# A change to a kernel

A Trainium2 kernel in raw Bass. Each change is traced through the code before it is run; then its result is given, and at the end why.

## The inputs

From the reference program:

~~~python
D_MODEL = 1024
BATCH = 1
SEQ = 1024
DEPTH = 2
DEC_BATCH = 8
DEC_SEQ = 16
PAST_LEN = 256
CHUNK = 64
HEAD_DIM = 64
D_MIX = D_MODEL
D_CONV = D_MIX // 4
CONV_WIDTH = 3
D_ATTN = D_MIX // 2
ATTN_HEADS = D_ATTN // HEAD_DIM
KV_HEADS = 2
GQA_GROUP = ATTN_HEADS // KV_HEADS
D_KV = KV_HEADS * HEAD_DIM
WINDOW = 128
WIN_CHUNKS = WINDOW // CHUNK
ROPE_DIM = HEAD_DIM // 4
ROPE_THETA = 500000.0
D_GMLP = D_MIX // 4
GMLP_HEADS = D_GMLP // HEAD_DIM
GMLP_CHUNK = 128
D_FF = 4 * D_MODEL
D_IN_PROJ = 3 * D_CONV + D_ATTN + 2 * D_KV + 2 * D_GMLP
EPS = 1e-6
kernel_name = "hymba_style_streaming_conv_swa_gmlp"
_drawn_inputs = setup_inputs
def setup_inputs(seed: int = 0) -> dict:
    key = jax.random.key(seed)
    ks = jax.random.split(key, 20)
    f32 = jnp.float32
    def nrm(k, shape, s):
        return jax.random.normal(k, shape, f32) * s
    w_buf = min(WINDOW, PAST_LEN)
    return {
        "x_prompt": nrm(ks[0], (BATCH, SEQ, D_MODEL), 1.0),
        "x_sample": nrm(ks[1], (DEC_BATCH, DEC_SEQ, D_MODEL), 1.0),
        "cache_conv": nrm(ks[2], (DEPTH, DEC_BATCH, CONV_WIDTH - 1, D_CONV), 1.0),
        "cache_k": nrm(ks[3], (DEPTH, DEC_BATCH, w_buf, KV_HEADS, HEAD_DIM), 1.0),
        "cache_v": nrm(ks[4], (DEPTH, DEC_BATCH, w_buf, KV_HEADS, HEAD_DIM), 1.0),
        "w_norm1": 1.0 + nrm(ks[5], (DEPTH, D_MODEL), 0.02),
        "w_in": nrm(ks[6], (DEPTH, D_MODEL, D_IN_PROJ), D_MODEL ** -0.5),
        "w_conv": nrm(ks[7], (DEPTH, CONV_WIDTH, D_CONV), CONV_WIDTH ** -0.5),
        "attn_sinks": nrm(ks[8], (DEPTH, ATTN_HEADS), 1.0),
        "gmlp_ln_g": 1.0 + nrm(ks[9], (DEPTH, D_GMLP), 0.02),
        "gmlp_ln_b": nrm(ks[10], (DEPTH, D_GMLP), 0.02),
        "w_spatial": nrm(ks[11], (DEPTH, GMLP_HEADS, GMLP_CHUNK, GMLP_CHUNK), GMLP_CHUNK ** -0.5),
        "b_spatial": 1.0 + nrm(ks[12], (DEPTH, GMLP_HEADS, GMLP_CHUNK), 0.1),
        "w_group_norm": 1.0 + nrm(ks[13], (DEPTH, D_MIX), 0.02),
        "w_out": nrm(ks[14], (DEPTH, D_MIX, D_MODEL), D_MIX ** -0.5),
        "w_norm2": 1.0 + nrm(ks[15], (DEPTH, D_MODEL), 0.02),
        "w_ff1": nrm(ks[16], (DEPTH, D_MODEL, D_FF), D_MODEL ** -0.5),
        "w_ff2": nrm(ks[17], (DEPTH, D_FF, D_MODEL), D_FF ** -0.5),
        "w_norm_final": 1.0 + nrm(ks[18], (D_MODEL,), 0.02),
    }
def setup_inputs(seed=0):
    import zlib
    import numpy as np
    out = dict(_drawn_inputs(seed))
    spreads = {}
    factors = {'attn_sinks': 6.944,
     'gmlp_ln_g': 21.339,
     'gmlp_ln_b': 20.396,
     'w_group_norm': 2.885,
     'w_norm2': 2.678,
     'w_norm_final': 24.488}
    for name, (base, spread) in spreads.items():
        noise = np.random.default_rng([zlib.crc32(name.encode()), seed]).standard_normal(out[name].shape)
        drawn = base * np.exp(spread * noise) if base else spread * noise
        out[name] = __import__('jax').numpy.asarray(drawn.astype(out[name].dtype))
    for name, factor in factors.items():
        out[name] = (out[name] * factor).astype(out[name].dtype)
    return out
~~~

## The kernel

This version passes the check below. Parts that the changes do not touch are left out, as marked.

~~~python
from contextlib import ExitStack
import numpy as np
import concourse.bass as bass
from concourse import mybir
F32 = mybir.dt.float32
F32R = mybir.dt.float32r
ALU = mybir.AluOpType
ACT = mybir.ActivationFunctionType
AX_X = mybir.AxisListType.X
P = 128
D = 1024
SEQ = 1024
DEPTH = 2
# ... lines 14 to 21 left out
ROPE = 16
# ... lines 23 to 25 left out
TS = T - 1
ROWS = T * P
KD = D // P
GROUPS = 3
GW = ROWS // GROUPS
FB = 16
# ... lines 32 to 35 left out
COL_CONV, COL_Q, COL_KVU, COL_VG = 0, 768, 1280, 1792
U_CONV, U_KVU, U_VG, U_Q, U_OUT, U_FF, U_END = 0, 16, 24, 32, 40, 56, 120
PAD_IDS = range(12, 16)
UNITS = U_END - len(PAD_IDS)
RAW = 4
# ... lines 41 to 50 stand in the diff
    whole, i = divmod(i, U_END)
    return whole * UNITS + i - len([p for p in PAD_IDS if p < i])
class Signal:
    def __init__(self, nc, ctx, name, plan, now, by=1, primed=None):
# ... lines 55 to 57 left out
        self.now, self.by, self.n, self.seen = now, by, 0, {}
# ... lines 59 to 66 left out
    def at(self, key):
        n = self.plan.get(key, self.by)
        return self.sem, self.now["l"] * self.plan.get("total", self.by) + n + self.base
# ... lines 70 to 72 left out
class Primed:
# ... lines 74 to 76 left out
    def count(self, n):
        return self.sem, n + 1
def program(nc, io, plan):
# ... lines 80 to 83 left out
    with ExitStack() as ctx:
        cursor = [16512]
        def place(name, shape, dt=F32, at=None):
            size = int(np.prod(shape[1:])) * 4
            if at is None:
                at = cursor[0]
                cursor[0] += (size + 15) // 16 * 16
            return nc.alloc_sbuf_tensor_at(name, shape, dt, offset=at, align_bytes=16)
        x = place("x", [P, T, D])
        hTh = place("hT_hi", [P, KD, ROWS], F32R)
# ... lines 94 to 102 stand in the diff
        yc = place("yc", [P, 2, ROWS], at=base_u + 18432)
        base_c = base_u + 27648
        aT = place("aT", [P, ROWS], at=base_c)
# ... lines 106 to 111 left out
        wh = place("w_hi", [P, 8, 512], F32R)
        wl = place("w_lo", [P, 8, 512], F32R)
        raw = place("w_raw", [P, RAW, 512])
        base_n = cursor[0]
# ... lines 116 to 125 left out
        kn = place("kn", [P, 2, P], at=base_n + 8192)
        vn = place("vn", [P, 2, 256], at=base_n + 9216)
        yg = place("yg", [P, 256], at=base_n + 11264)
# ... lines 129 to 150 stand in the diff
        vs = place("vs", [KEYS_S, DEC_BATCH, P], at=base_r + 2048)
# ... lines 152 to 154 left out
        sinb = place("sinb", [P, T, ROPE])
# ... lines 156 to 161 stand in the diff
        gcT = place("gcT", [P, 6])
# ... lines 163 to 182 left out
        es = place("es", [P, HEADS])
# ... lines 184 to 190 stand in the diff
            return Signal(nc, ctx, name, plan, now, by, primed)
        def plain(name):
            return ctx.enter_context(nc.semaphore(name))
# ... lines 194 to 198 left out
        w_hi_done = plain("w_hi_done")
        w_ready = Primed(nc, ctx, "w_ready", primed)
        w_used = Primed(nc, ctx, "w_used", primed)
# ... lines 202 to 215 stand in the diff
        g2_in = sig("g2_in", 16)
# ... lines 217 to 222 left out
        norm_T, norm_hi, norm_lo = sig("norm_T", primed=primed), sig("norm_hi"), sig("norm_lo")
# ... lines 224 to 245 left out
        def tile(t):
            return slice(t * P, (t + 1) * P)
        def side_index(n, t, grp):
            return (n * T + t) * 2 + grp
        def attn_index(n, t):
# ... lines 251 to 258 stand in the diff
            return ORDER[n % len(ORDER)]
        def sum_count(grp, which, j):
            return now["l"] * SUMS + (grp * 4 + which) * HALF + j + 1
        def pair_bank(n, p):
            return (6, 7, 4, 5, 0, 1)[(HALF * n + p) % 6]
# ... lines 264 to 274 left out
        def norm_banks(w, t):
            first = (0, 2)[t % 2] if w == 1 else (6, 4)[t % 2]
            return first, first + 1
        def ids_of_w1(b):
            return U_FF + 4 * b
        def load_x(engine, tiles):
            for t in tiles:
                src = x_prompt[0, tile(t), :] if t < TS else x_sample.rearrange("b s d -> (b s) d")
                engine.dma_start(x[:, t, :], src).then_inc(x_in[t], 16)
        @block.sync
        def _(sp):
# ... lines 286 to 302 left out
            def cols_unit(n, shift, ks, k0, c0):
                s = n % RAW
                dst = raw[:, s, :].rearrange("p (k e) -> p k e", k=4)
                unit(n, shift, dst, ks[bass.ds(k0, 4), :, bass.ds(c0, P)].rearrange("k p e -> p k e"))
            def w1_units(n, shift, f0):
# ... lines 308 to 328 stand in the diff
                    load(gN[:], w_norm1[bass.ds(l, 1), :].broadcast_to([P, D]), g1_in)
                for cb in range(6):
                    if cb == 4:
                        sp.wait_ge(*norm_T.at((1, TS)))
# ... lines 333 to 339 left out
                    col = COL_CONV + (cb % 3) * 256 + (cb // 3) * P
# ... lines 341 to 360 left out
                for part in range(2):
                    for n in range(2):
                        for j in range(4):
                            i = real(U_OUT + 8 * part + 4 * n + j)
                            cols = slice(n * 512, n * 512 + 512)
                            if part == 1:
                                src = w_out[bass.ds(l, 1), 256:768, cols].rearrange(
                                    "l (g h d) e -> h (l g) d e", g=2, h=G4)[j]
                            else:
                                src = out_rows[bass.ds(l * D + (0, 1, 6, 7)[j] * P, P), cols]
# ... lines 371 to 418 stand in the diff
                dst = y_prompt[0, tile(t), :] if t < TS else y_sample.rearrange("b s d -> (b s) d")
                sp.wait_ge(fin_y, k + 1)
                sp.dma_start(dst, xn[:, k % 2, :]).then_inc(fin_out[k % 2], 16)
            sp.wait_ge(fin_out[0], 16 * ((T + 1) // 2))
            sp.wait_ge(fin_out[1], 16 * (T // 2))
        @block.gpsimd
        def _(pool):
# ... lines 426 to 448 left out
            def next_powers(layers):
                for k, t in enumerate(final_order(layers)):
                    pool.wait_ge(next_ss, layers * T + k + 1)
                    here()
                    nc.gpsimd.tensor_scalar(ms[:, t:t + 1], ss[:, t:t + 1], 1.0 / D, EPS, ALU.mult,
                                            ALU.add).then_inc(next_ms, 1)
                    pool.wait_ge(next_ms, layers * T + k + 1)
                    nc.gpsimd.tensor_tensor(rs[:, t:t + 1], ms[:, t:t + 1], nhalf[:, 0:1], ALU.pow).then_inc(next_r, 1)
            next_powers(0)
            for l in range(DEPTH):
# ... lines 459 to 464 stand in the diff
                    load(gcT[:, c:c + 1], w_group[bass.ds(l, 1), c * P:(c + 1) * P].rearrange("l p -> p l"), layer_in)
# ... lines 466 to 505 left out
                here()
# ... lines 507 to 514 stand in the diff
            pool.wait_ge(*outs.at("last"))
        @block.scalar
        def _(act):
            def split(ids, cols=512):
                for i in ids:
                    l, n = now["l"], real(i)
                    act.wait_ge(raw_in[n % RAW], l * (16 * UNITS // RAW) + 16 * (n // RAW + 1))
                    act.wait_ge(*w_used.count(slot_free(i, l)))
                    if l > 0 and i < 8:
                        act.wait_ge(pair_done, l * PAIRS - (HALF if i < 4 else 0))
                    nc.scalar.activation(wh[:, i % 8, 0:cols], raw[:, n % RAW, 0:cols],
                                         ACT.Copy).then_inc(w_hi_done, 1)
# ... lines 527 to 534 left out
            def next_sum(layers, t):
                k = final_order(layers).index(t)
                if layers == 0:
# ... lines 538 to 545 stand in the diff
                    act.wait_ge(e_added, layers * 2 * FGROUPS)
                if layers > 0 or k >= 1:
                    act.wait_ge(next_ss, layers * T + k)
                nc.scalar.activation(squares[:], x[:, t, :], ACT.Square,
                                     accum_out=ss[:, t:t + 1]).then_inc(next_ss, 1)
            def norm_high(w, t):
                for h, bank in enumerate(norm_banks(w, t)):
                    act.wait_ge(*norm_T.at((w, t)))
                    nc.scalar.activation(hTh[:, 4 * h:4 * h + 4, tile(t)],
                                         ps[:, bank, :].rearrange("p (k n) -> p k n", k=4),
                                         ACT.Copy).then_inc(*norm_hi.tick((w, t, h)))
# ... lines 557 to 563 stand in the diff
                            act.wait_ge(h1_full, (l * CHUNKS + c) * (GROUPS - 1) + g + 1)
                        else:
                            act.wait_ge(*w_used.count(l * UNITS + real(ids_of_w1(c // 2) + 2 * (c % 2) + 2)))
                        nc.scalar.activation(q[:, s, g * GW:(g + 1) * GW], ps[:, banks[g], 0:GW],
                                             ACT.Relu).then_inc(relu_done.sem, 1)
                    if g >= 1:
                        act.wait_ge(*relu_done.count(cnt + h_count(c, g - 1)))
                        qv = q[:, s, (g - 1) * GW:g * GW]
# ... lines 572 to 614 stand in the diff
            def copy_part(n, p):
                grp = n // len(ORDER)
                act.wait_ge(pair_done, pair_count(n, p))
# ... lines 618 to 623 left out
            for l in range(DEPTH):
                now["l"] = l
# ... lines 626 to 632 stand in the diff
                    if t + ahead < T:
                        next_sum(l, t + ahead)
                split(range(4, 8))
# ... lines 636 to 770 left out
                for t in range(T + 2):
# ... lines 772 to 775 left out
                    if 2 <= t <= 5:
                        split([U_FF + t - 2])
# ... lines 778 to 793 stand in the diff
                        for p in range(HALF):
                            copy_part(n, p)
                    if kind == "P2":
# ... lines 797 to 804 left out
        def _(dve):
# ... lines 806 to 815 left out
            def split(ids, cols=512):
                for i in ids:
                    lo_unit(real(i), i % 8, now["l"] * UNITS + real(i) + 1, cols)
# ... lines 819 to 845 left out
            def conv_z(c):
# ... lines 847 to 853 left out
                for g in range(GROUPS):
# ... lines 855 to 859 left out
                    last = V.tensor_tensor(zT[:, 2 + g * GW:2 + g * GW + n], bank[:, 0:n],
                                           aT[:, g * GW:g * GW + n], ALU.mult)
                    if g == GROUPS - 1:
                        last = V.tensor_tensor(zs[:, :, 2:], bank[:, n:GW].rearrange("p (b q) -> p b q", b=DEC_BATCH),
# ... lines 864 to 926 left out
            def mixed_low(t):
                dve.wait_ge(*mix_hi.at(t))
                for k0, k1, src in ((0, 2, ycg[:]), (2, 6, yat[:]),
                                    (6, 8, u_sb[:, t, :].rearrange("p (c n) -> p c n", c=2))):
                    last = V.tensor_tensor(hTl[:, k0:k1, tile(t)], src, hTh[:, k0:k1, tile(t)].bitcast(F32),
# ... lines 932 to 947 left out
            def final_rows(k):
# ... lines 949 to 951 left out
                dve.wait_ge(next_r, DEPTH * T + k + 1)
                if k >= 2:
# ... lines 954 to 997 stand in the diff
                ins.then_inc(t_made, 1)
# ... lines 999 to 1015 stand in the diff
                                ALU.subtract).then_inc(z_lo_done, 1)
            def add_pair(n, p):
                kind, grp = kind_of(n), n // len(ORDER)
                dve.wait_ge(pair_done, pair_count(n, p))
# ... lines 1020 to 1036 left out
                elif kind == "P7":
                    link(V.tensor_tensor(part[p][:], bank, part[p][:], ALU.add))
                    rows = x[:, HALF + p, :].rearrange("p (n d) -> p n d", n=2)
# ... lines 1040 to 1051 left out
            for l in range(DEPTH):
# ... lines 1053 to 1168 left out
                for t in range(T + 2):
# ... lines 1170 to 1173 left out
                    if t >= 2:
# ... lines 1175 to 1197 stand in the diff
                        if kind == "P2" and j == 2:
                            z_low(grp, 2)
                            z_low(grp, 3)
# ... lines 1201 to 1209 stand in the diff
            for k in range(T):
                if k < HALF:
                    add_pair(STAGES - 1, k)
                final_rows(k)
        @block.tensor
        def _(pe):
            def product(out, sh, sl, mh, ml, first, last):
                pe.matmul(out, sh, mh, start=first, stop=False)
                pe.matmul(out, sh, ml, start=False, stop=False)
                return pe.matmul(out, sl, mh, start=False, stop=last)
# ... lines 1220 to 1346 left out
            def values(t):
# ... lines 1348 to 1362 left out
                else:
                    pe.wait_ge(*vs_in.at("last"))
                    for b in range(DEC_BATCH):
                        for g in range(2):
                            rows = slice(64 * g, 64 * g + 64)
# ... lines 1368 to 1398 left out
            def ff1(b, groups=range(GROUPS), chunks=(0, 1)):
                l = now["l"]
                for cc in chunks:
                    c = 2 * b + cc
                    for g in groups:
                        if c >= 2:
                            pe.wait_ge(*relu_done.count(l * CHUNKS * GROUPS + h_count(c - 2, g)))
                        ins = cols_by_rows(ps[:, 3 * cc + g, 0:GW], g, ids_of_w1(b) + 2 * cc)
                        if g < GROUPS - 1:
# ... lines 1408 to 1442 stand in the diff
                if p == HALF - 1:
                    eighth_rows(n)
                if p == 1 and kind == "P2":
                    z_rows(n // len(ORDER), (0, 1))
                r = HALF * n + p
                if r >= 6:
                    pe.wait_ge(x_added, pair_count(0, 0) + r - 6)
                else:
# ... lines 1451 to 1459 stand in the diff
            pe.wait_ge(const_set, 2)
            for l in range(DEPTH):
# ... lines 1462 to 1597 left out
    half = ROPE // 2
# ... lines 1599 to 1621 left out
~~~

## The check

Each version is built for the chip and then run in the instruction-level simulator with its race detector on. The run must end, and the outputs must be finite and agree with the reference within bounds. A version can fail by a data race, a semaphore race, a deadlock, NaN or inf, wrong values, a read of memory that it has not written, or a refusal by the build. The simulator fills memory that was never written with NaN and refuses most reads of bytes that still belong to an earlier tile.

## Change 1, to the kernel above

~~~diff
--- before.py
+++ after.py
@@ -41,10 +41,11 @@
 CHUNKS = 2 * FB
 HALF = 4
 ORDER = ("P1", "P2", "P5", "P6", "P3", "P7", "P4")
-PER_GROUP = 2 * HALF
-FGROUPS = CHUNKS // PER_GROUP
+FGROUPS = FB // HALF
 STAGES = FGROUPS * len(ORDER)
-OPS = 2 * HALF * STAGES
+OPS = HALF * STAGES
+ROW_OPS = ("P1", "P2", "P5", "P7", "P4", "P6", "P3")
+STORES = len(ROW_OPS) * FB
 PAIRS = HALF * STAGES
 SUMS = 4 * HALF * FGROUPS
 def real(i):
@@ -94,9 +95,7 @@
         hTl = place("hT_lo", [P, KD, ROWS], F32R)
         base_u = cursor[0]
         q = place("q", [P, 4, ROWS], at=base_u)
-        fh = [place("f_hi0", [P, HALF, 512], F32R, at=base_u + 18432), place("f_hi1", [P, HALF, 512], F32R, at=base_u)]
-        fl = [place("f_lo0", [P, HALF, 512], F32R, at=base_u + 26624),
-              place("f_lo1", [P, HALF, 512], F32R, at=base_u + 8192)]
+        row_op = place("row_op", [P, 4, 2, 512], F32R, at=base_u + 18432)
         u_sb = place("u_sb", [P, T, 256], at=base_u)
         kT = place("kT", [P, ROWS], at=base_u + 9216)
         v_sb = place("v_sb", [P, T, P], at=base_u + 13824)
@@ -129,22 +128,18 @@
         base_r = cursor[0]
         cursor[0] += 6144
         base_h = base_u - 2 * KD * ROWS * 4
-        a11 = place("a11", [P, HALF, 512], at=base_n)
-        b11 = place("b11", [P, HALF, 512], at=base_n + 8192)
-        b12 = place("b12", [P, HALF, 512], at=base_h)
-        b21 = place("b21", [P, HALF, 512], at=base_h + 8192)
-        b22 = place("b22", [P, HALF, 512], at=base_h + 16384)
-        a12 = place("a12", [P, HALF, 512], at=base_h + 24576)
-        a21 = place("a21", [P, HALF, 512], at=base_h + 32768)
-        a22 = place("a22", [P, HALF, 512], at=base_h + 40960)
-        e_raw = place("e_raw", [P, 2, HALF * P], at=base_h + 49152)
-        e_hi = place("e_hi", [P, 2, HALF, P], F32R, at=base_h + 53248)
-        e_lo = place("e_lo", [P, 2, HALF, P], F32R, at=base_h + 57344)
-        zh = place("z_hi", [P, 2, 512], F32R, at=base_h + 61440)
-        zl = place("z_lo", [P, 2, 512], F32R, at=base_h + 65536)
-        part = [place(f"part{p}", [P, 512], at=at)
-                for p, at in enumerate((base_h + 69632, base_h + 71680, base_u + 34816, base_n + 16384))]
-        sums = raw
+        ring = [place(f"ring{n}", [P, HALF, 2, 512], F32R, at=at)
+                for n, at in enumerate((base_n, base_h, base_h + 16384, base_u + 9216))]
+        b11 = raw
+        b12 = place("b12", [P, HALF, 512], at=base_h + 32768)
+        b21 = place("b21", [P, HALF, 512], at=base_h + 40960)
+        b22 = place("b22", [P, HALF, 512], at=base_h + 49152)
+        zh = place("z_hi", [P, 2, 512], F32R, at=base_h + 57344)
+        zl = place("z_lo", [P, 2, 512], F32R, at=base_h + 61440)
+        last_in = place("last_in", [P, HALF, 2, 2, P], F32R, at=base_h + 65536)
+        part = [place(f"part{p}", [P, 512], at=base_u + 2048 * p) for p in range(HALF)]
+        s_one = place("s_one", [P, 512], at=base_u + 34816)
+        s_two = place("s_two", [P, 512], at=base_n + 16384)
         kcT = place("kcT", [P, 512], at=base_r)
         wsT = place("wsT", [P, 4, P], at=base_r + 2048)
         wsS = place("wsS", [P, 4, P], at=base_r + 4096)
@@ -156,6 +151,7 @@
         base_l = cursor[0]
         lng = place("lng", [P, 256])
         lnb = place("lnb", [P, 256])
+        last_op = place("last_op", [P, 2, 2, P], F32R, at=base_l)
         ycg = place("ycg", [P, 2, P], at=base_l)
         vmix = place("vmix", [P, P], at=base_l + 1024)
         wcT = place("wcT", [P, 2, 3])
@@ -184,7 +180,8 @@
         den = place("den", [P, HEADS])
         assert cursor[0] <= 229344, cursor[0]
         ps = ctx.enter_context(nc.psum_tensor("ps", [P, 8, 512], F32))
-        ff_rows = nc.dram_tensor("ff_rows", [DEPTH, CHUNKS, P, ROWS], F32).ap()
+        ff_ops = nc.dram_tensor("ff_ops", [DEPTH, len(ROW_OPS), FB, P, 2, 512], F32R).ap()
+        ff_last = nc.dram_tensor("ff_last", [DEPTH, FB, P, 2, 2, P], F32R).ap()
         now = {"l": 0}
         primed = []
         def sig(name, by=1, primed=None):
@@ -202,14 +199,16 @@
         h1_full = plain("h1_full")
         relu_done = Primed(nc, ctx, "relu_done", primed)
         q_done = plain("q_done")
-        q_sent = [plain(f"q_sent{n}") for n in range(4)]
-        a_in = {name: plain(f"{name}_in") for name in ("a11", "a12", "a21", "a22", "b11", "b12", "b21", "b22")}
-        e_in = [plain(f"e_in{n}") for n in range(2)]
+        row_sums, row_hi, row_lo = plain("row_sums"), plain("row_hi"), plain("row_lo")
+        row_sent = [plain(f"row_sent{n}") for n in range(4)]
+        last_hi, last_lo, last_sent = plain("last_hi"), plain("last_lo"), plain("last_sent")
+        ring_in = [plain(f"ring_in{n}") for n in range(4)]
+        b_in = {name: plain(f"{name}_in") for name in ("b11", "b12", "b21", "b22")}
+        last_landed = plain("last_landed")
         op_hi, op_lo = plain("op_hi"), plain("op_lo")
-        e_hi_done, e_lo_done = plain("e_hi_done"), plain("e_lo_done")
         z_hi_done, z_lo_done, z_used = plain("z_hi_done"), plain("z_lo_done"), plain("z_used")
         part_set = plain("part_set")
-        s_made, t_made = plain("s_made"), plain("t_made")
+        t_made = plain("t_made")
         pair_done, x_added, e_added = plain("pair_done"), plain("x_added"), plain("e_added")
         layer_in = sig("layer_in", 16)
         g1_in = sig("g1_in", 16)
@@ -251,8 +250,16 @@
             return 4 * T + n * T + t
         def h_count(c, g):
             return c * GROUPS + g + 1
-        def op_count(n, j, side):
-            return now["l"] * OPS + 2 * (HALF * n + j) + side + 1
+        def op_count(n, j):
+            return now["l"] * OPS + HALF * n + j + 1
+        def row_count(b, k):
+            return now["l"] * STORES + len(ROW_OPS) * b + k + 1
+        def row_parts(b):
+            first, second = q[:, (2 * b) % 4, :], q[:, (2 * b + 1) % 4, :]
+            return {"P1": first[:, 0:512], "P2": second[:, 0:512], "P4": second[:, 512:SEQ], "P5": s_one[:],
+                    "P6": s_two[:], "P3": s_one[:], "P7": first[:, 512:SEQ]}
+        def ring_landed(n):
+            return ring_in[n % 4], 16 * (now["l"] * (STAGES // 4) + n // 4 + 1)
         def pair_count(n, p):
             return now["l"] * PAIRS + HALF * n + p + 1
         def kind_of(n):
@@ -308,21 +315,32 @@
                 for c in range(2):
                     for hk in range(2):
                         cols_unit(n + 2 * c + hk, shift, ff1_k, now["l"] * KD + 4 * hk, f0 + c * P)
-            def store_chunk(c):
-                sp.wait_ge(q_done, now["l"] * CHUNKS + c + 1)
-                sp.dma_start(ff_rows[now["l"], c], q[:, c % 4, :]).then_inc(q_sent[c % 4], 16)
+            def store_rows(b):
+                for k, name in enumerate(ROW_OPS):
+                    o = len(ROW_OPS) * b + k
+                    sp.wait_ge(row_lo, row_count(b, k))
+                    sp.dma_start(ff_ops[now["l"], k, b], row_op[:, o % 4]).then_inc(row_sent[o % 4], 16)
+                sp.wait_ge(last_lo, now["l"] * FB + b + 1)
+                sp.dma_start(ff_last[now["l"], b], last_op[:]).then_inc(last_sent, 16)
+            def rows_stored(grp):
+                for n in range(4):
+                    sp.wait_ge(row_sent[n], 16 * (now["l"] * (STORES // 4) + len(ROW_OPS) * (grp + 1)))
+                sp.wait_ge(last_sent, 16 * (now["l"] * FB + HALF * (grp + 1)))
             def load_w2(dst, name, grp, half, col):
-                c0 = grp * PER_GROUP + half * HALF
-                src = w_ff2[now["l"], c0 * P:(c0 + HALF) * P, col:col + 512].rearrange("(j p) e -> p j e", p=P)
-                sp.dma_start(dst[:], src).then_inc(a_in[name], 16)
-            def load_ff(dst, name, grp, half, row):
-                c0 = grp * PER_GROUP + half * HALF
-                src = ff_rows[now["l"], c0:c0 + HALF, :, row:row + 512].rearrange("j p n -> p j n")
-                sp.dma_start(dst[:], src).then_inc(a_in[name], 16)
-            def load_e(grp, half):
-                c0 = grp * PER_GROUP + half * HALF
-                src = ff_rows[now["l"], c0:c0 + HALF, :, SEQ:].rearrange("j p n -> p j n")
-                sp.dma_start(e_raw[:, half, :].rearrange("p (j n) -> p j n", j=HALF), src).then_inc(e_in[half], 16)
+                f0 = grp * HALF * 2 * P
+                rows = w_ff2[now["l"], f0:f0 + HALF * 2 * P, col:col + 512].rearrange("(j h p) e -> h p j e", h=2, p=P)
+                sp.dma_start(dst[:], rows[half]).then_inc(b_in[name], 16)
+            def load_ring(n):
+                grp = n // len(ORDER)
+                if n >= 4:
+                    sp.wait_ge(pair_done, pair_count(n - 4, HALF - 1))
+                src = ff_ops[now["l"], ROW_OPS.index(kind_of(n)), grp * HALF:(grp + 1) * HALF]
+                sp.dma_start(ring[n % 4][:].rearrange("p j h n -> p j (h n)"),
+                             src.rearrange("j p h n -> p j (h n)")).then_inc(ring_in[n % 4], 16)
+            def load_last(grp):
+                src = ff_last[now["l"], grp * HALF:(grp + 1) * HALF]
+                sp.dma_start(last_in[:].rearrange("p j h c n -> p j (h c n)"),
+                             src.rearrange("j p h c n -> p j (h c n)")).then_inc(last_landed, 16)
             for l in range(DEPTH):
                 now["l"] = l
                 if l == 0:
@@ -371,48 +389,44 @@
                             unit(i, 0, raw[:, i % RAW, :], src)
                 for b in range(FB):
                     w1_units(real(ids_of_w1(b)), 0, b * 2 * P)
-                    for c in range(2 * b - 4, 2 * b - 2):
-                        if c >= 0:
-                            store_chunk(c)
-                    if b == FB - 1:
-                        sp.wait_ge(*norm_T.at((2, TS)))
-                        load_w2(b11, "b11", 0, 0, 0)
-                        for s in range(4):
-                            sp.wait_ge(q_sent[s], l * 16 * (CHUNKS // 4) + 16 * 2)
-                        load_ff(a11, "a11", 0, 0, 0)
-                for c in range(2 * FB - 4, 2 * FB):
-                    store_chunk(c)
+                    if b >= 3:
+                        store_rows(b - 3)
+                store_rows(FB - 3)
+                sp.wait_ge(*norm_T.at((2, TS)))
+                sp.wait_ge(*w_ready.count((l + 1) * UNITS))
+                rows_stored(0)
+                load_w2(b11, "b11", 0, 0, 0)
+                load_ring(0)
+                store_rows(FB - 2)
                 sp.wait_ge(*w_used.count((l + 1) * UNITS))
-                sp.nop(nofuse=True)
-                load_e(0, 0)
                 load_w2(b21, "b21", 0, 1, 0)
-                load_ff(a12, "a12", 0, 1, 0)
+                load_ring(1)
+                load_last(0)
                 load_w2(b12, "b12", 0, 0, 512)
-                load_e(0, 1)
-                load_ff(a21, "a21", 0, 0, 512)
-                load_ff(a22, "a22", 0, 1, 512)
+                store_rows(FB - 1)
+                load_ring(2)
                 load_w2(b22, "b22", 0, 1, 512)
-                for grp in range(1, FGROUPS):
+                rows_stored(FGROUPS - 1)
+                load_ring(3)
+                for grp in range(FGROUPS):
                     m = grp * len(ORDER)
-                    for s in range(4):
-                        sp.wait_ge(q_sent[s], l * 16 * (CHUNKS // 4) + 16 * 2 * (grp + 1))
-                    sp.wait_ge(op_lo, op_count(m - 2, HALF - 1, 1))
-                    sp.wait_ge(t_made, sum_count(grp - 1, 3, HALF - 1))
-                    sp.wait_ge(pair_done, pair_count(m - 3, HALF - 1))
-                    load_ff(a11, "a11", grp, 0, 0)
-                    load_w2(b11, "b11", grp, 0, 0)
-                    load_e(grp, 0)
-                    load_ff(a12, "a12", grp, 1, 0)
-                    load_e(grp, 1)
-                    load_w2(b12, "b12", grp, 0, 512)
-                    load_ff(a21, "a21", grp, 0, 512)
-                    load_w2(b22, "b22", grp, 1, 512)
-                    sp.wait_ge(op_lo, op_count(m - 1, HALF - 1, 1))
-                    load_w2(b21, "b21", grp, 1, 0)
-                    load_ff(a22, "a22", grp, 1, 512)
+                    for n in range(m + 4, m + 4 + len(ORDER)):
+                        if n < STAGES:
+                            load_ring(n)
+                        if grp + 1 < FGROUPS and n == m + 8:
+                            sp.wait_ge(t_made, sum_count(grp, 3, HALF - 1))
+                            sp.wait_ge(op_lo, op_count(m + 3, HALF - 1))
+                            load_w2(b11, "b11", grp + 1, 0, 0)
+                            sp.wait_ge(op_lo, op_count(m + 5, HALF - 1))
+                            load_w2(b12, "b12", grp + 1, 0, 512)
+                            load_w2(b22, "b22", grp + 1, 1, 512)
+                            load_last(grp + 1)
+                        if grp + 1 < FGROUPS and n == m + 9:
+                            sp.wait_ge(op_lo, op_count(m + 6, HALF - 1))
+                            load_w2(b21, "b21", grp + 1, 1, 0)
                 if l + 1 < DEPTH:
                     sp.wait_ge(t_made, (l + 1) * SUMS)
-                    sp.wait_ge(op_lo, op_count(STAGES - 2, HALF - 1, 1))
+                    sp.wait_ge(pair_done, pair_count(STAGES - 4, HALF - 1))
                     now["l"] = l + 1
                     load(gN[:], w_norm1[bass.ds(l + 1, 1), :].broadcast_to([P, D]), g1_in)
             for k, t in enumerate(final_order(DEPTH)):
@@ -459,6 +473,8 @@
                 now["l"] = l
                 pool.wait_ge(*mix_lo.before(TS))
                 here()
+                if l > 0:
+                    pool.wait_ge(last_sent, 16 * l * FB)
                 for c in range(2):
                     load(wcT[:, c, :], w_conv[l, :, c * P:(c + 1) * P].rearrange("j p -> p j"),
                          layer_in)
@@ -507,8 +523,7 @@
                 load(gN[:], w_norm2[bass.ds(l, 1), :].broadcast_to([P, D]), g2_in)
                 powers()
                 if l == DEPTH - 1:
-                    pool.wait_ge(op_lo, op_count(STAGES - 2, HALF - 1, 1))
-                    pool.wait_ge(t_made, (l + 1) * SUMS)
+                    pool.wait_ge(pair_done, pair_count(STAGES - 4, HALF - 1))
                     pool.dma_start(gN[:], w_final.rearrange("(a d) -> a d", a=1).broadcast_to([P, D])).then_inc(fin_in, 16)
                 next_powers(l + 1)
             pool.wait_ge(*conv_sent.at("last"))
@@ -538,8 +553,7 @@
                     act.wait_ge(x_in[t], 16)
                 elif t < HALF:
                     act.wait_ge(x_added, (layers - 1) * PAIRS + HALF * (STAGES - 3) + t + 1)
-                    act.wait_ge(t_made, layers * SUMS)
-                    act.wait_ge(op_lo, layers * OPS - 2 * HALF)
+                    act.wait_ge(pair_done, layers * PAIRS - 3 * HALF)
                 elif t < TS:
                     act.wait_ge(x_added, (layers - 1) * PAIRS + HALF * (STAGES - 1) + t - HALF + 1)
                 else:
@@ -557,7 +571,12 @@
             def relu_sq(c):
                 l, s, banks = now["l"], c % 4, (3 * (c % 2), 3 * (c % 2) + 1, 3 * (c % 2) + 2)
                 cnt = l * CHUNKS * GROUPS
-                act.wait_ge(q_sent[s], 16 * (l * (CHUNKS // 4) + c // 4))
+                if c >= 4:
+                    act.wait_ge(row_lo, row_count(c // 2 - 2, len(ROW_OPS) - 1))
+                    act.wait_ge(last_lo, l * FB + c // 2 - 1)
+                elif l > 0:
+                    act.wait_ge(x_added, l * PAIRS)
+                    act.wait_ge(pair_done, l * PAIRS)
                 for g in range(GROUPS + 1):
                     if g < GROUPS:
                         if g < GROUPS - 1:
@@ -572,43 +591,37 @@
                         sq = nc.scalar.activation(qv, qv, ACT.Square)
                         if g == GROUPS:
                             sq.then_inc(q_done, 1)
-            def op_sources(n):
-                kind, grp, l = kind_of(n), n // len(ORDER), now["l"]
-                landed = 16 * (l * FGROUPS + grp + 1)
-                made = (l * FGROUPS + grp) * 4 * HALF
-                w = {"P1": (b11, a_in["b11"], landed, 0), "P2": (b21, a_in["b21"], landed, 0),
-                     "P3": (b22, a_in["b22"], landed, 0), "P4": (b21, t_made, sum_count(grp, 3, 0), 1),
-                     "P5": (b11, t_made, sum_count(grp, 0, 0), 1), "P6": (b11, t_made, sum_count(grp, 1, 0), 1),
-                     "P7": (b12, t_made, sum_count(grp, 2, 0), 1)}[kind]
-                f = {"P1": (a11, a_in["a11"], landed, 0), "P2": (a12, a_in["a12"], landed, 0),
-                     "P4": (a22, a_in["a22"], landed, 0), "P5": (sums, s_made, made + 1, 1),
-                     "P6": (sums, s_made, made + HALF + 1, 1), "P3": (sums, s_made, made + 2 * HALF + 1, 1),
-                     "P7": (a21, s_made, made + 3 * HALF + 1, 1)}[kind]
-                return w, f
+            def rows_high(b, ks):
+                l = now["l"]
+                parts = row_parts(b)
+                for k in ks:
+                    o, name = len(ROW_OPS) * b + k, ROW_OPS[k]
+                    act.wait_ge(row_sent[o % 4], 16 * (l * (STORES // 4) + o // 4))
+                    act.wait_ge(row_sums, (l * FB + b) * 4 + {"P5": 1, "P7": 2, "P6": 3, "P3": 4}.get(name, 0))
+                    act.wait_ge(q_done, l * CHUNKS + 2 * b + 2)
+                    nc.scalar.activation(row_op[:, o % 4, 0, :], parts[name], ACT.Copy).then_inc(row_hi, 1)
+            def last_high(b):
+                act.wait_ge(last_sent, 16 * (now["l"] * FB + b))
+                act.wait_ge(q_done, now["l"] * CHUNKS + 2 * b + 2)
+                first = (2 * b) % 4
+                nc.scalar.activation(last_op[:, 0], q[:, first:first + 2, SEQ:], ACT.Copy).then_inc(last_hi, 1)
             def op_high(n):
-                half = n % 2
+                half, kind, grp, l = n % 2, kind_of(n), n // len(ORDER), now["l"]
                 if n >= 2:
                     act.wait_ge(pair_done, pair_count(n - 2, HALF - 1))
                 elif n == 0:
                     act.wait_ge(*released(ids_of_w1(FB - 1) - 1))
                 else:
                     act.wait_ge(*released(ids_of_w1(FB - 1) + 3))
-                    for s in range(4):
-                        act.wait_ge(q_sent[s], 16 * (now["l"] + 1) * (CHUNKS // 4))
-                (w, w_sem, w_n, w_by), (f, f_sem, f_n, f_by) = op_sources(n)
+                w = {"P1": b11, "P2": b21, "P3": b22, "P4": b21, "P5": b11, "P6": b11, "P7": b12}[kind]
                 for j in range(HALF):
-                    act.wait_ge(w_sem, w_n + w_by * j)
+                    if kind in ("P1", "P2", "P3"):
+                        act.wait_ge(b_in[{"P1": "b11", "P2": "b21", "P3": "b22"}[kind]], 16 * (l * FGROUPS + grp + 1))
+                    else:
+                        act.wait_ge(t_made, sum_count(grp, ("P5", "P6", "P7", "P4").index(kind), j))
                     nc.scalar.activation(wh[:, HALF * half + j, :], w[:, j, :], ACT.Copy).then_inc(op_hi, 1)
-                    act.wait_ge(f_sem, f_n + f_by * j)
-                    nc.scalar.activation(fh[half][:, j, :], f[:, j, :], ACT.Copy).then_inc(op_hi, 1)
-            def e_high(grp, half):
-                act.wait_ge(e_in[half], 16 * (now["l"] * FGROUPS + grp + 1))
-                if grp > 0:
-                    act.wait_ge(pair_done, pair_count(grp * len(ORDER) - 3, HALF - 1))
-                nc.scalar.activation(e_hi[:, half], e_raw[:, half, :].rearrange("p (j n) -> p j n", j=HALF),
-                                     ACT.Copy).then_inc(e_hi_done, 1)
             def z_high(grp, js):
-                act.wait_ge(a_in["b12"], 16 * (now["l"] * FGROUPS + grp + 1))
+                act.wait_ge(b_in["b12"], 16 * (now["l"] * FGROUPS + grp + 1))
                 act.wait_ge(z_used, 2 * (now["l"] * FGROUPS + grp) + js[0] // 2)
                 for j in js:
                     nc.scalar.activation(zh[:, j % 2, :], b12[:, j, :], ACT.Copy).then_inc(z_hi_done, 1)
@@ -626,7 +639,7 @@
                 ahead = AHEAD if l == 0 else HALF
                 if l > 0:
                     act.wait_ge(op_lo, l * OPS)
-                    act.wait_ge(pair_done, l * PAIRS - 2 * HALF)
+                    act.wait_ge(pair_done, l * PAIRS - HALF)
                 for t in range(T):
                     split(first_splits(t))
                     norm_high(1, t)
@@ -778,16 +791,19 @@
                 for b in range(FB):
                     if b + 1 < FB:
                         split(range(ids_of_w1(b + 1), ids_of_w1(b + 1) + 4))
-                    else:
+                    if b >= 1:
+                        rows_high(b - 1, range(0, 4))
+                    relu_sq(2 * b)
+                    if b >= 1:
+                        rows_high(b - 1, range(4, 7))
+                        last_high(b - 1)
+                    if b == FB - 1:
                         op_high(0)
-                    relu_sq(2 * b)
                     relu_sq(2 * b + 1)
+                rows_high(FB - 1, range(7))
+                last_high(FB - 1)
                 for n in range(STAGES - 1):
                     kind, grp = kind_of(n), n // len(ORDER)
-                    if kind == "P1":
-                        e_high(grp, 0)
-                    if kind == "P2":
-                        e_high(grp, 1)
                     op_high(n + 1)
                     if kind == "P1":
                         z_high(grp, (0, 1))
@@ -954,44 +970,62 @@
                     dve.wait_ge(fin_out[k % 2], 16 * (k // 2))
                 V.scalar_tensor_tensor(xn[:, k % 2, :], x[:, t, :], rs[:, t:t + 1], gN[:], ALU.mult,
                                        ALU.mult).then_inc(fin_y, 1)
-            def row_sum(n, j):
-                kind, grp, l = kind_of(n), n // len(ORDER), now["l"]
-                landed = 16 * (l * FGROUPS + grp + 1)
-                made = (l * FGROUPS + grp) * 4 * HALF
-                if kind == "P5":
-                    dve.wait_ge(a_in["a21"], landed)
-                    dve.wait_ge(a_in["a22"], landed)
-                    if grp > 0:
-                        dve.wait_ge(op_lo, op_count(n - 5, j, 1))
-                    ins = V.tensor_tensor(sums[:, j, :], a21[:, j, :], a22[:, j, :], ALU.add)
-                elif kind == "P6":
-                    dve.wait_ge(op_lo, op_count(n - 1, j, 1))
-                    ins = V.tensor_tensor(sums[:, j, :], sums[:, j, :], a11[:, j, :], ALU.subtract)
-                elif kind == "P3":
-                    dve.wait_ge(op_lo, op_count(n - 1, j, 1))
-                    ins = V.tensor_tensor(sums[:, j, :], a12[:, j, :], sums[:, j, :], ALU.subtract)
-                elif kind == "P7":
-                    dve.wait_ge(s_made, made + j + 1)
-                    ins = V.tensor_tensor(a21[:, j, :], a11[:, j, :], a21[:, j, :], ALU.subtract)
+            def rows_sum(b, which):
+                l = now["l"]
+                first, second = q[:, (2 * b) % 4, :], q[:, (2 * b + 1) % 4, :]
+                done = (l * FB + b) * 4
+                if which == 1:
+                    dve.wait_ge(q_done, l * CHUNKS + 2 * b + 2)
+                    if b > 0:
+                        dve.wait_ge(row_lo, row_count(b - 1, 6))
+                    ins = V.tensor_tensor(s_one[:], first[:, 512:SEQ], second[:, 512:SEQ], ALU.add)
+                elif which == 2:
+                    dve.wait_ge(row_sums, done + 1)
+                    ins = V.tensor_tensor(first[:, 512:SEQ], first[:, 0:512], first[:, 512:SEQ], ALU.subtract)
+                elif which == 3:
+                    dve.wait_ge(row_sums, done + 1)
+                    ins = V.tensor_tensor(s_two[:], s_one[:], first[:, 0:512], ALU.subtract)
                 else:
-                    return
-                ins.then_inc(s_made, 1)
+                    dve.wait_ge(row_sums, done + 3)
+                    dve.wait_ge(row_lo, row_count(b, ROW_OPS.index("P5")))
+                    ins = V.tensor_tensor(s_one[:], second[:, 0:512], s_two[:], ALU.subtract)
+                ins.then_inc(row_sums, 1)
+            def rows_low(b, ks):
+                parts = row_parts(b)
+                for k in ks:
+                    o = len(ROW_OPS) * b + k
+                    dve.wait_ge(row_hi, row_count(b, k))
+                    V.tensor_tensor(row_op[:, o % 4, 1, :], parts[ROW_OPS[k]], row_op[:, o % 4, 0, :].bitcast(F32),
+                                    ALU.subtract).then_inc(row_lo, 1)
+            def last_low(b):
+                dve.wait_ge(last_hi, now["l"] * FB + b + 1)
+                first = (2 * b) % 4
+                V.tensor_tensor(last_op[:, 1], q[:, first:first + 2, SEQ:], last_op[:, 0].bitcast(F32),
+                                ALU.subtract).then_inc(last_lo, 1)
+            def rows_low_all(b):
+                for which in (1, 2, 3):
+                    rows_sum(b, which)
+                rows_low(b, range(0, 3))
+                rows_sum(b, 4)
+                rows_low(b, range(3, 7))
+                last_low(b)
             def column_sum(n, j):
                 kind, grp, l = kind_of(n), n // len(ORDER), now["l"]
                 landed = 16 * (l * FGROUPS + grp + 1)
                 if kind == "P5":
-                    dve.wait_ge(a_in["b12"], landed)
-                    dve.wait_ge(op_lo, op_count(n - 2, j, 0))
+                    dve.wait_ge(b_in["b12"], landed)
+                    dve.wait_ge(op_lo, op_count(n - 2, j))
                     ins = V.tensor_tensor(b11[:, j, :], b12[:, j, :], b11[:, j, :], ALU.subtract)
                 elif kind == "P6":
-                    dve.wait_ge(a_in["b22"], landed)
-                    dve.wait_ge(op_lo, op_count(n - 1, j, 0))
+                    dve.wait_ge(b_in["b22"], landed)
+                    dve.wait_ge(op_lo, op_count(n - 1, j))
                     ins = V.tensor_tensor(b11[:, j, :], b22[:, j, :], b11[:, j, :], ALU.subtract)
                 elif kind == "P7":
                     dve.wait_ge(z_lo_done, (l * FGROUPS + grp) * HALF + j + 1)
                     ins = V.tensor_tensor(b12[:, j, :], b22[:, j, :], b12[:, j, :], ALU.subtract)
                 elif kind == "P4":
                     dve.wait_ge(t_made, sum_count(grp, 1, j))
+                    dve.wait_ge(op_lo, op_count(n - 5, j))
                     ins = V.tensor_tensor(b21[:, j, :], b21[:, j, :], b11[:, j, :], ALU.subtract)
                 else:
                     return
@@ -999,17 +1033,9 @@
             def op_low(n, j):
                 half, kind = n % 2, kind_of(n)
                 w = {"P1": b11, "P2": b21, "P3": b22, "P4": b21, "P5": b11, "P6": b11, "P7": b12}[kind]
-                f = {"P1": a11, "P2": a12, "P4": a22, "P5": sums, "P6": sums, "P3": sums, "P7": a21}[kind]
-                dve.wait_ge(op_hi, op_count(n, j, 0))
+                dve.wait_ge(op_hi, op_count(n, j))
                 V.tensor_tensor(wl[:, HALF * half + j, :], w[:, j, :], wh[:, HALF * half + j, :].bitcast(F32),
                                 ALU.subtract).then_inc(op_lo, 1)
-                dve.wait_ge(op_hi, op_count(n, j, 1))
-                V.tensor_tensor(fl[half][:, j, :], f[:, j, :], fh[half][:, j, :].bitcast(F32),
-                                ALU.subtract).then_inc(op_lo, 1)
-            def e_low(grp, half):
-                dve.wait_ge(e_hi_done, 2 * (now["l"] * FGROUPS + grp) + half + 1)
-                V.tensor_tensor(e_lo[:, half], e_raw[:, half, :].rearrange("p (j n) -> p j n", j=HALF),
-                                e_hi[:, half].bitcast(F32), ALU.subtract).then_inc(e_lo_done, 1)
             def z_low(grp, j):
                 dve.wait_ge(z_hi_done, (now["l"] * FGROUPS + grp) * HALF + j + 1)
                 V.tensor_tensor(zl[:, j % 2, :], b12[:, j, :], zh[:, j % 2, :].bitcast(F32),
@@ -1175,23 +1201,27 @@
                         norm_low(2, t - 2)
                     if 2 <= t <= 5:
                         split([U_FF + t - 2])
-                for b in range(1, FB):
-                    split(range(ids_of_w1(b), ids_of_w1(b) + 4))
+                for b in range(1, FB + 1):
+                    if b < FB:
+                        split(range(ids_of_w1(b), ids_of_w1(b) + 4))
+                        if b >= 2:
+                            rows_low_all(b - 2)
+                    else:
+                        rows_low_all(FB - 2)
                 for j in range(HALF):
                     op_low(0, j)
+                rows_low_all(FB - 1)
                 for n in range(STAGES - 1):
                     kind, grp = kind_of(n), n // len(ORDER)
-                    if kind == "P1":
-                        e_low(grp, 0)
-                    if kind == "P2":
-                        e_low(grp, 1)
-                    if n == 0:
-                        column_sum(1, 0)
-                        row_sum(1, 0)
+                    if kind in ("P2", "P5"):
+                        column_sum(n + 1, 0)
                     for j in range(HALF):
-                        if j + 1 < HALF:
+                        if kind in ("P2", "P5") and j + 1 < HALF:
                             column_sum(n + 1, j + 1)
-                            row_sum(n + 1, j + 1)
+                        if kind == "P6":
+                            column_sum(n + 2, j)
+                        if kind == "P3":
+                            column_sum(n + 2, j)
                         op_low(n + 1, j)
                         if j >= 1:
                             add_pair(n, j - 1)
@@ -1201,9 +1231,6 @@
                     if kind == "P1":
                         z_low(grp, 0)
                         z_low(grp, 1)
-                    if n + 2 < STAGES:
-                        column_sum(n + 2, 0)
-                        row_sum(n + 2, 0)
                     add_pair(n, HALF - 1)
                     if kind in ("P2", "P3"):
                         add_eighth(grp, 0 if kind == "P2" else 1)
@@ -1408,35 +1435,33 @@
                             ins.then_inc(h1_full, 1)
             def z_rows(grp, js):
                 if js[0] == 0:
-                    pe.wait_ge(e_lo_done, 2 * (now["l"] * FGROUPS + grp) + 1)
                     if grp > 0:
                         pe.wait_ge(e_added, 2 * (now["l"] * FGROUPS + grp))
                 for j in js:
                     pe.wait_ge(z_lo_done, (now["l"] * FGROUPS + grp) * HALF + j + 1)
-                    ins = product(ps[:, 3, :], e_hi[:, 0, j, :], e_lo[:, 0, j, :], zh[:, j % 2, :], zl[:, j % 2, :],
+                    ins = product(ps[:, 3, :], last_in[:, j, 0, 0, :], last_in[:, j, 1, 0, :], zh[:, j % 2, :], zl[:, j % 2, :],
                                   j == 0, False)
                 ins.then_inc(z_used, 1)
             def eighth_rows(n):
                 kind, grp, half = kind_of(n), n // len(ORDER), n % 2
                 done = 2 * (now["l"] * FGROUPS + grp)
                 if kind == "P1":
-                    pe.wait_ge(e_lo_done, done + 1)
+                    pe.wait_ge(last_landed, 16 * (now["l"] * FGROUPS + grp + 1))
                     if grp > 0:
                         pe.wait_ge(e_added, done - 1)
                     for j in range(HALF):
                         s = HALF * half + j
-                        product(ps[:, 2, :], e_hi[:, 0, j, :], e_lo[:, 0, j, :], wh[:, s, :], wl[:, s, :], j == 0, False)
+                        product(ps[:, 2, :], last_in[:, j, 0, 0, :], last_in[:, j, 1, 0, :], wh[:, s, :], wl[:, s, :], j == 0, False)
                 if kind == "P2":
-                    pe.wait_ge(e_lo_done, done + 2)
                     for j in range(HALF):
                         s = HALF * half + j
-                        product(ps[:, 2, :], e_hi[:, 1, j, :], e_lo[:, 1, j, :], wh[:, s, :], wl[:, s, :], False,
+                        product(ps[:, 2, :], last_in[:, j, 0, 1, :], last_in[:, j, 1, 1, :], wh[:, s, :], wl[:, s, :], False,
                                 j == HALF - 1)
                     z_rows(grp, (2, 3))
                 if kind == "P3":
                     for j in range(HALF):
                         s = HALF * half + j
-                        product(ps[:, 3, :], e_hi[:, 1, j, :], e_lo[:, 1, j, :], wh[:, s, :], wl[:, s, :], False,
+                        product(ps[:, 3, :], last_in[:, j, 0, 1, :], last_in[:, j, 1, 1, :], wh[:, s, :], wl[:, s, :], False,
                                 j == HALF - 1)
             def pair_product(n, p):
                 kind, half = kind_of(n), n % 2
@@ -1451,9 +1476,12 @@
                     pe.wait_ge(*relu_done.count((now["l"] + 1) * CHUNKS * GROUPS))
                 for j in range(HALF):
                     if p == 0:
-                        pe.wait_ge(op_lo, op_count(n, j, 1))
+                        if j == 0:
+                            pe.wait_ge(*ring_landed(n))
+                        pe.wait_ge(op_lo, op_count(n, j))
                     s = HALF * half + j
-                    ins = product(ps[:, pair_bank(n, p), :], fh[half][:, j, tile(p)], fl[half][:, j, tile(p)],
+                    f = ring[n % 4]
+                    ins = product(ps[:, pair_bank(n, p), :], f[:, j, 0, tile(p)], f[:, j, 1, tile(p)],
                                   wh[:, s, :], wl[:, s, :], j == 0, j == HALF - 1)
                 ins.then_inc(pair_done, 1)
             pe.wait_ge(ident_set, 2)
~~~

### Trace

1. The diff, hunk by hunk.
 - Constants: `OPS = HALF * STAGES`, new `ROW_OPS` and `STORES`. FGROUPS = 16/4 = 4, STAGES = 28, OPS = 112, STORES = 112.
 - SBUF: the f_hi/f_lo, a11..a22 and e tiles go. `row_op`, four `ring` tiles, `last_in`, `s_one`, `s_two` and `last_op` come in, `b11 = raw`, and `part` moves to base_u.
 - DRAM: `ff_rows` (F32) becomes `ff_ops` and `ff_last` in F32R.
 - Semaphores: row_sums/row_hi/row_lo/row_sent, last_hi/last_lo/last_sent, ring_in, b_in and last_landed replace q_sent, a_in, e_in, the e_hi/e_lo pair and s_made.
 - SP: `store_rows`, `rows_stored`, `load_ring` and `load_last`, with a new group loop.
 - Pool: a `last_sent` wait, and changed gN waits.
 - ACT: `relu_sq` waits, `rows_high`, `last_high`, and a shorter `op_high`.
 - DVE: `rows_sum`, `rows_low`, `last_low`, and `column_sum` placement.
 - PE: operands come from `ring` and `last_in`.

2. Bytes. hT_hi and hT_lo take 8*1152*4 = 36864 each, so base_h = base_u - 73728. ring1 is 0..16384 from base_h, ring2 to 32768, b12 to 40960, b21 to 49152, b22 to 57344, zh to 61440, zl to 65536, and last_in (4*2*2*128*4 = 8192) to 73728, ending exactly at base_u. From base_u: q 0..18432, row_op 18432..34816, s_one to 36864, part 0..8192, ring3 9216..25600. From base_n: ring0 0..16384, s_two to 18432. The cursor does not grow. The overlaps to test are ring3 with q slots 2 and 3 and row_op, and part with q slots 0 and 1.

3. Does ring3 load over live data? `load_ring(3)` follows `rows_stored(FGROUPS - 1)`, which needs row_sent = 16*(28l+28) on each slot and all last_sent. Every store follows row_lo, so the reads of q and row_op are over. part0 is first written by ACT's copy_part(0, 0), which waits for pair_done of pair_product(0, 0), hence for op_lo of op_low(0, j), which DVE makes after rows_low_all(14). That call's row_hi and last_hi waits cover ACT's reads of slots 0 and 1, and b=15 uses slots 2 and 3.

4. Row operand pipeline, b=0. ACT at its trip 1 fills slots 0..3 with P1, P2, P5, P7. P5 needs row_sums 1, from DVE after split(2). k=4 needs row_sent[0] = 16, the store SP issues after w1_units(3). Those raw slots free with DVE's split(2), whose high halves ACT wrote at the start of trip 1, so there is no cycle. At middle trip b, `relu_sq(2b)` waits for row_lo of b-2, which DVE makes after split(b).

5. Last trip: is op_high(0) before relu_sq(31) a deadlock? It needs b11. SP reaches that load after store_rows(13), w_ready and rows_stored(0), none of which needs relu_sq(31). rows_high(14, 4..6) needs store (14,0), issued right after ring0's load. SP's later w_used wait needs ff1(15), whose banks wait for relu 28 and 29. No circle appears.

6. DMA semaphores: can two stores fill one count? Store o+4 needs row_lo, hence row_hi, hence ACT's row_sent wait for store o, so there is one in flight per semaphore. last_sent is chained the same way, and ring_in[n%4] through pair_done(n-4). Counts per layer are 28 on each row_sent and 7 on each ring_in, matching `STORES // 4` and `STAGES // 4`.

7. Sums. S1 = A21 + A22, S2 = S1 - A11, S3 = A11 - A21, S4 = A12 - S2. `rows_sum` writes these, and s_one is rewritten only after row_lo of P5. w_ff2's `(j h p)` split pairs chunk 2b with half 0, as the row operands do.

8. Column sums. P5 waits for op_lo of P1, P6 for P5, P7 for z_lo_done, P4 for op_lo of P2. The t_made order is P5, P6, P7, P4, as `sum_count` assumes. Reloads: b11 follows t_made of P4's sum, b12 and b22 follow op_lo of P7, b21 follows op_lo of P4. last_in reloads after load_ring(m+8), hence after pair_done of P3, its last reader.

9. Layer end. gN over ring0 waits for pair_done of stage 24, ring0's last user (24 % 4 = 0). norm_high needs stage 26, which covers ring1 and ring2. lng over last_op waits for last_sent. The rest of the base_n tiles and the pool's cache stores lie in lines left out.

10. Is each new DMA legal on its queue? Both kinds are issued by SP, which is hardware descriptor generation. `sp.dma_start(ff_ops[now["l"], k, b], row_op[:, o % 4])` has an F32R source and an F32R destination, since `ff_ops` is declared `F32R` and `row_op` is placed as `F32R`. `load_ring` goes from F32R DRAM into F32R `ring`, and `ff_last`, `last_op` and `last_in` are F32R too. The equal dtypes look like a plain copy. The Trainium skill, in "DMA: Bandwidth & Descriptors", says that a float32r source is read as float32, so a float32r destination always counts as a cast. It adds that a cast during DMA belongs to the GpSimd queue alone, enforced at build time.

11. Does any printed line turn these views into F32? `.bitcast(F32)` stands on DVE inputs such as `row_op[:, o % 4, 0, :].bitcast(F32)`, but not in `store_rows`, `load_ring` or `load_last`; their rearranges keep the dtype. The code before stored `q` (F32) to `ff_rows` (F32) and loaded F32 tiles such as a11 and e_raw. F32R tiles were made by ACT and DVE writes, so the changed lines bring in the first printed DMAs with an F32R destination. All three new functions hit the rule.

12. Remaining operands. `last_op[:, 0]` and `q[:, first:first+2, SEQ:]` are both [P, 2, 128], and first is 0 or 2. PE takes F32R on both sides from `ring` and `last_in`. These are legal.

13. Weighing. Slots, counts and queue orders close on the printed lines. The DMAs into F32R destinations from SP break a build-time rule on every schedule, before anything is simulated. The forecast is a refusal by the build; the doubt left is whether the builder treats equal F32R dtypes as a plain copy.

Verdict before the run: the build refuses it (chance of passing: 22 in 100).

### Result

The version was refused by the build.

~~~text
ValueError: only gpsimd can initiate dmas that cast (dtypes that differ, or float32r to float32r), but attempted to cast in_=AP(tensor=SBTensorHandle(name='row_op_53', shape=VecI64([128, 4, 2, 512]), dtype=dt.float32r, base_partition=0, manual_sbuf_range=(145536, 161920), manual_base_name='row_op', donated_from=None), offset=0, ap=[[4096, 128], [512, 2], [1, 512]], const_val=None, runtime_checks=(), dep_tracking_offset=None) to out=AP(tensor=DRamTensorHandle(name='ff_ops', shape=VecI64([2, 7, 16, 128, 2, 512]), dtype=dt.float32r, base_partition=0, manual_sbuf_range=None, manual_base_name=None, donated_from=None), offset=0, ap=[[1024, 128], [512, 2], [1, 512]], const_val=None, runtime_checks=(), dep_tracking_offset=None)
  line 1645, in kernel: program(nc, args, plan)
  line 291, in program: @block.sync
  line 393, in _: store_rows(b - 3)
  line 322, in store_rows: sp.dma_start(ff_ops[now["l"], k, b], row_op[:, o % 4]).then_inc(row_sent[o % 4], 16)
~~~

## Why change 1 failed

Another version passed the same check. Against the failing version:

~~~diff
--- before.py
+++ after.py
@@ -180,8 +180,8 @@
         den = place("den", [P, HEADS])
         assert cursor[0] <= 229344, cursor[0]
         ps = ctx.enter_context(nc.psum_tensor("ps", [P, 8, 512], F32))
-        ff_ops = nc.dram_tensor("ff_ops", [DEPTH, len(ROW_OPS), FB, P, 2, 512], F32R).ap()
-        ff_last = nc.dram_tensor("ff_last", [DEPTH, FB, P, 2, 2, P], F32R).ap()
+        ff_ops = nc.dram_tensor("ff_ops", [DEPTH, len(ROW_OPS), FB, P, 2, 512], F32).ap()
+        ff_last = nc.dram_tensor("ff_last", [DEPTH, FB, P, 2, 2, P], F32).ap()
         now = {"l": 0}
         primed = []
         def sig(name, by=1, primed=None):
@@ -319,9 +319,9 @@
                 for k, name in enumerate(ROW_OPS):
                     o = len(ROW_OPS) * b + k
                     sp.wait_ge(row_lo, row_count(b, k))
-                    sp.dma_start(ff_ops[now["l"], k, b], row_op[:, o % 4]).then_inc(row_sent[o % 4], 16)
+                    sp.dma_start(ff_ops[now["l"], k, b], row_op[:, o % 4].bitcast(F32)).then_inc(row_sent[o % 4], 16)
                 sp.wait_ge(last_lo, now["l"] * FB + b + 1)
-                sp.dma_start(ff_last[now["l"], b], last_op[:]).then_inc(last_sent, 16)
+                sp.dma_start(ff_last[now["l"], b], last_op[:].bitcast(F32)).then_inc(last_sent, 16)
             def rows_stored(grp):
                 for n in range(4):
                     sp.wait_ge(row_sent[n], 16 * (now["l"] * (STORES // 4) + len(ROW_OPS) * (grp + 1)))
@@ -335,11 +335,11 @@
                 if n >= 4:
                     sp.wait_ge(pair_done, pair_count(n - 4, HALF - 1))
                 src = ff_ops[now["l"], ROW_OPS.index(kind_of(n)), grp * HALF:(grp + 1) * HALF]
-                sp.dma_start(ring[n % 4][:].rearrange("p j h n -> p j (h n)"),
+                sp.dma_start(ring[n % 4][:].bitcast(F32).rearrange("p j h n -> p j (h n)"),
                              src.rearrange("j p h n -> p j (h n)")).then_inc(ring_in[n % 4], 16)
             def load_last(grp):
                 src = ff_last[now["l"], grp * HALF:(grp + 1) * HALF]
-                sp.dma_start(last_in[:].rearrange("p j h c n -> p j (h c n)"),
+                sp.dma_start(last_in[:].bitcast(F32).rearrange("p j h c n -> p j (h c n)"),
                              src.rearrange("j p h c n -> p j (h c n)")).then_inc(last_landed, 16)
             for l in range(DEPTH):
                 now["l"] = l
~~~

The message rejects `sp.dma_start(ff_ops[now["l"], k, b], row_op[:, o % 4])`, reached from `store_rows(b - 3)`. Its source `row_op` is `dt.float32r` and its destination `ff_ops` is `dt.float32r`. The rule comes from the message, "only gpsimd can initiate dmas that cast (dtypes that differ, or float32r to float32r)", and the DMA page of the Trainium skill agrees: a float32r source is read as float32, so a float32r destination always casts, and casting belongs to the GpSimd queue.

The DMA is issued by `sp`, so the builder raises while `program` is being built, at the first such call it reaches. The stores into `ff_last` and the loads into `ring` and `last_in` have the same F32R pair of dtypes and would meet the same rule; that they would be refused in turn is not run.

The repair declares `ff_ops` and `ff_last` as `F32` and puts `.bitcast(F32)` on `row_op`, `last_op`, `ring` and `last_in` inside the DMAs. Source and destination are then both F32, a plain copy that SP may issue. This is a cure: the bytes moved are those that ACT and DVE wrote, and PE still reads the tiles as F32R.

On a chip. The build refuses this version, so no program exists and nothing reaches a chip.

The trace in hindsight. The forecast was right, and by the real cause. Step 10 decided it by comparing the dtypes of both sides of each new `sp.dma_start` with the cast rule; step 11 confirmed that no printed view turns them into F32. The result settles the doubt left in step 13: the builder does refuse equal F32R dtypes. One clause of step 12 is loose: `ring` and `last_in` give PE only the stationary operands, while the moving ones come from `wh`, `wl`, `zh` and `zl`, which are F32R too, so its conclusion stands. The recounted byte sums of step 2, the 28 stores per `row_sent` and the 7 loads per `ring_in` hold. Step 9 left the remaining base_n tiles and the cache stores to lines not printed. The slot and ordering steps 3 to 8 concern code that the repair leaves unchanged apart from the bitcasts, and that version passed.

To carry over. When a change sends a float32r tile through a DMA from a queue other than GpSimd, check the dtype of both ends: float32r to float32r counts as a cast and is refused, while float32 views of the same bytes are a plain copy.
